# A change to a kernel

A Trainium2 kernel in Tile for eight cores. Each change is traced through the code before it is run; then its result is given, and at the end why.

## The inputs

From the reference program:

~~~python
D_MODEL = 1024
BATCH = 1
SEQ = 128
DEPTH = 1
DEC_BATCH = 1
DEC_SEQ = 512
PAST_LEN = 128
GRID_W = 64
FFT_GROUPS = 4
FFT_GC = 128
FFT_W = FFT_GROUPS * FFT_GC
SGU_GROUPS = 4
SGU_GC = 128
SGU_W = SGU_GROUPS * SGU_GC
SGU_CHUNK = 128
GLA_H = 4
GLA_DK = 128
GLA_DV = 256
GLA_LR = 16
GLA_GATE_NORM = 16.0
GLA_CHUNK = 64
D_FF = 2816
N_BRANCH = 3
N_ADA = 6
LN_EPS = 1e-5
SPLITS = [FFT_W, SGU_W, SGU_W, GLA_H * GLA_DK, GLA_H * GLA_DK, GLA_H * GLA_DV, GLA_H * GLA_DV, 2 * GLA_LR, N_BRANCH * D_MODEL]
D_IN = sum(SPLITS)
kernel_name = "hybrid_fourier_sgu_gla_diffusion_step"
_first_inputs = setup_float32
_narrow_inputs = setup_float32
~~~

The reference program's inputs, by name, type and shape, before any split over the cores:

~~~text
x_prompt: bfloat16 [1, 128, 1024]
x_sample: bfloat16 [1, 512, 1024]
state_gla: bfloat16 [1, 1, 2, 4, 128, 256]
c: bfloat16 [1, 1024]
c_ctx: bfloat16 [1024]
w_in: bfloat16 [1, 1024, 7712]
b_merge: bfloat16 [1, 3, 1024]
w_fft_out: bfloat16 [1, 512, 1024]
sgu_g: bfloat16 [1, 512]
sgu_ws: bfloat16 [1, 4, 128, 128]
sgu_b: bfloat16 [1, 4, 128]
w_sgu_out: bfloat16 [1, 512, 1024]
gla_w2: bfloat16 [1, 2, 16, 512]
gla_b: bfloat16 [1, 2, 512]
gla_norm_g: bfloat16 [1, 256]
w_gla_out: bfloat16 [1, 1024, 1024]
w_o: bfloat16 [1, 1024, 1024]
ln1_g: bfloat16 [1, 1024]
ln1_b: bfloat16 [1, 1024]
w_ada: bfloat16 [1, 1024, 6144]
b_ada: bfloat16 [1, 6144]
w_up: bfloat16 [1, 1024, 5632]
w_dw: bfloat16 [1, 3, 3, 2816]
b_dw: bfloat16 [1, 2816]
w_down: bfloat16 [1, 2816, 1024]
ln2_g: bfloat16 [1, 1024]
ln2_b: bfloat16 [1, 1024]
~~~

## The kernel

This version passes the check below. Parts that the changes do not touch are left out, as marked.

~~~python
import numpy as np
import concourse.bass as bass
from concourse import mybir
from concourse.libnrt import PhysicalAddress, get_dma_mask_from_physical, logical_to_physical_core_id
ALL = ("core_a", "core_b", "hbm")
PAIR = ("core_a", "core_b")
G8 = [list(range(8))]
BF = mybir.dt.bfloat16
F32 = mybir.dt.float32
A = mybir.AluOpType
ACT = mybir.ActivationFunctionType
EPS = 1e-5
ALPHA = 2.0 ** 0.25
I32 = mybir.dt.int32
def input_shard_spec():
    return {
        "x_prompt": (None, ALL, None),
        "x_sample": (None, ALL, None),
        "c": (None, ALL),
        "c_ctx": (ALL,),
        "w_ada": (None, ALL, None),
        "sgu_ws": (None, PAIR, None, None),
# ... lines 23 to 33 left out
def _consts(b16):
# ... lines 35 to 69 left out
    for k in range(16):
        oh[k, k, :] = 1.0
    return cc, cs, dft, dfp, rsel, oh
def kernel(tc, ins, outs):
    nc = tc.nc
# ... lines 75 to 77 left out
    def pin(r):
        prev = last.get(r.ins.engine)
        if prev is not None:
            tc.add_manual_dep(
                r.ins, prev, mybir.DependencyInfo(mybir.DependencyClass.NoSync, mybir.DependencyReason.DATA), reason="program order")
        last[r.ins.engine] = r.ins.name
        return r
    class Ordered:
        def __init__(self, eng):
            self.eng = eng
        def __getattr__(self, name):
            f = getattr(self.eng, name)
            def call(*a, **k):
                return pin(f(*a, **k))
            return call
    v_, s_, g_, t_ = [Ordered(e) for e in (nc.vector, nc.scalar, nc.gpsimd, nc.tensor)]
    cc_np, cs_np, dft_np, dfp_np, rsel_np, oh_np = _consts(b16)
    cc_d = nc.inline_tensor(cc_np.astype(b16), name="c_misc")
    cs_d = nc.inline_tensor(cs_np.astype(b16), name="c_cs")
    dft_d = nc.inline_tensor(dft_np.astype(b16), name="c_dft")
    dfp_d = nc.inline_tensor(dfp_np.astype(b16), name="c_dfp")
    rsel_d = nc.inline_tensor(rsel_np.astype(b16), name="c_rsel")
    oh_d = nc.inline_tensor(oh_np.astype(b16), name="c_oh")
    xp = ins["x_prompt"]
    xs = ins["x_sample"]
    w_in = ins["w_in"]
    w_ada = ins["w_ada"]
    with tc.sbuf_pool(name="sb", bufs=1) as sb, tc.psum_pool(name="ps", bufs=1) as ps:
        share = dict(
            xnr="R10b", xT0="ocs", xn0="R2f", ocr="R10b", yr="R10b", hT="R10c", part="R10c",
            w_uas="ada2", w_ugs0="w_vv", w_ugs1="S0", h2pr="R2h", rmr1="R8a", dft="R8a", dg="R8a", afr="R5c", h2r0="R5c", ubr="R5d", h2r1="R5d",
            eP0="E0", gel0="E0", eP1="E1", gel1="E1", eN0="E2", gel2="E2", eN1="E3", act0="E3", qT="E4", act1="E4", kT="E5", act2="E5", sm0="sm0", tr="E8", nrm="nrm", ors="E8", rc="E9", mT="E9", fT="E6", afs="E6", o2="E7", ubs="E7",
            w_g0="R2h", w_os0="R2h", w_g1="R2i", w_os1="R2i", w_r="R2j", gb10="R2j", w_f="R2k", gb11="R2k",
            ada1="R4a", ap_="R4a",
            W0="R5a", x1="R5a", W1="R5b", cacc="R5b",
            w_q="R2a", rmr2="R2a", xn2="R2a", w_k="R2b", yo="R2b", m1="R2c", rg="R2d", m2="R2d", accb="R2d",
            sp="R2e", m3="R2e", xs1="R2f",
        )
        def T(shape, dt, name):
            return sb.tile(shape, dt, name=name, tag=share.get(name, name))
        def big(name):
            return ps.tile([128, 1024], F32, tag="big", bufs=2, name=name)
        def sm(name, dt=F32):
            return ps.tile([128, 512] if dt == F32 else [128, 1024], dt, tag="sm", bufs=4, name=name)
        def act(out, in_, func, **k):
            return s_.activation(out, in_, func, **k)
        flight = []
        def ld(dst, src, after=None, limit=3.0):
            r = pin(nc.sync.dma_start(out=dst, in_=src))
            n = dst.dtype_size() if hasattr(dst, "dtype_size") else 2
            row = dst.shape[-1] * n
            tot = n
            for e in dst.shape:
                tot *= e
            est = tot / (330.0 if row >= 512 else 180.0) / 1000.0
            dep, ahead = None, 0.0
            for prev, e in reversed(flight):
# ... lines 135 to 138 left out
            for d in (dep, after):
                if d is not None:
                    tc.add_manual_dep(
                        r.ins, d.ins.name,
                        mybir.DependencyInfo(mybir.DependencyClass.Sync, mybir.DependencyReason.DATA), reason="load order")
            flight.append((r, est))
            return r
        def wcols(dst, w, col, n, k0=0, k1=8, **k):
            ld(dst, w[0, 128 * k0:128 * k1, bass.ds(col, n)].rearrange("(k p) c -> p k c", p=128), **k)
        eps_t = T([128, 1], F32, "eps_t")
        v_.memset(eps_t[:], EPS)
        mhalf = T([128, 20], F32, "mhalf")
        v_.memset(mhalf[:], -0.5)
        cT = T([128, 2], BF, "cT")
        brow = T([48, 128], BF, "brow")
        cst = T([128, 8, 128], BF, "cst")
        ident = cst[:, 0, :]
        ada1 = T([128, 2048], BF, "ada1")
        xo = T([80, 1024], BF, "xo")
        def first(eng, dst, src):
            pin(eng.dma_start(out=dst, in_=src))
# ... lines 160 to 162 left out
        first(nc.scalar, cT[:, 1:2], ins["c_ctx"][:].rearrange("(p o) -> p o", o=1))
        first(nc.scalar, ident, cc_d[:, 0, :])
        for h in range(2):
            first(nc.sync, ada1[:, 1024 * h:1024 * h + 1024], w_ada[0, :, 1024 * h:1024 * h + 1024])
        warm = T([128, 1], F32, "warm")
        act(warm[:], eps_t[:], ACT.Tanh)
        pid = nc.sync.partition_id()
        pair = pid // 2
# ... lines 171 to 175 left out
        w2t = T([128, 256], BF, "w2t")
        g_.memset(w2t[64:128, :], 0.0)
        vrow = T([4, 128], BF, "vrow")
        CT = (128, 128, 96)
        one_t = T([128, 1], BF, "one_t")
        v_.memset(one_t[:], 1.0)
        def rsqrt_act(dst, var):
            act(dst, var, ACT.Abs_reciprocal_sqrt, bias=eps_t[0:var.shape[0], :])
        def rsqrt_pool(dst, src, pre=1.0):
            v_.tensor_scalar(dst, src, pre, EPS, A.mult, A.add)
            g_.tensor_tensor(dst, dst, mhalf[0:dst.shape[0], 0:dst.shape[1]], A.pow)
        def wide(name, use_big=False):
            if use_big:
                return [(big(name), 0, 640)]
            return [(sm(name + "a"), 0, 512), (sm(name + "b"), 512, 640)]
        def part_of(p, a, b):
            for t, c0, c1 in p:
                if c0 <= a and b <= c1:
                    return t[:, a - c0:b - c0]
            raise AssertionError
        def each(p, f):
            for t, c0, c1 in p:
                f(t[:, 0:c1 - c0], slice(c0, c1))
        def send(col, d, s, sem, **kw):
            inc = col.remote_dma_broadcast_einops(d, s, remote_sem=sem, **kw)
            pin(col.last_trigger)
            return inc
        def exchange(pairs, stream=None, **kw):
            with tc.collective(replica_groups=G8, shared_outs=[d for d, _ in pairs], sems=len(pairs), stream=stream) as col:
                for (d, s), sem in zip(pairs, col.sems):
                    inc = send(col, d, s, sem, **kw)
                    col.wait_inc(sem, inc, acquire=[d])
        def moments(t, name):
            st = T([80, 2, 6], F32, "st_" + name)
            mv = T([80, 2], F32, "mv_" + name)
            for h in range(2):
                v_.bn_stats(st[:, h, :], t[h])
            v_.bn_aggr(mv[:], st[:].rearrange("p a b -> p (a b)"))
            return mv
        mv0 = moments([xo[:, 0:512], xo[:, 512:1024]], "0")
        rs0 = T([80, 1], F32, "rs_0")
        rsqrt_pool(rs0[:], mv0[:, 1:2])
        ce = T([128, 2], F32, "ce")
        act(ce[:], cT[:], ACT.Tanh, scale=0.5)
        csl = T([128, 2], BF, "csl")
        v_.tensor_scalar(ce[:], ce[:], 0.5, 0.5, A.mult, A.add)
        v_.tensor_mul(csl[:], ce[:], cT[:])
        bT = T([128, 48], F32, "bT")
        def mods_mm(adat, nq, name):
            pm = sm("pm_" + name)
            for q in range(nq):
                t_.matmul(pm[:, 2 * q:2 * q + 2], lhsT=adat[:, 128 * q:128 * q + 128], rhs=csl[:], start=True, stop=True)
            mo = T([128, nq, 2], F32, "mo_" + name)
            v_.tensor_copy(mo[:], pm[:, 0:2 * nq].rearrange("p (q c) -> p q c", c=2))
            rmr = T([128, 8, nq, 2], F32, "rmr" + name)
            return mo, rmr
        def mods_sum(rmr, nq, boff, name):
            red = T([128, nq, 2], F32, "rd" + name)
            v_.tensor_reduce(red[:], rmr[:].rearrange("p r q c -> p q c r"), mybir.AxisListType.X, A.add)
            v_.tensor_tensor(red[:], red[:], bT[:, boff:boff + nq].unsqueeze(2).to_broadcast([128, nq, 2]), A.add)
            return red
        xn0 = T([80, 1024], BF, "xn0")
        for h in range(2):
            sl = slice(512 * h, 512 * h + 512)
            v_.tensor_scalar(xn0[:, sl], xo[:, sl], mv0[:, 0:1], rs0[:], A.subtract, A.mult)
        mo1, rmr1 = mods_mm(ada1, 16, "1")
        exchange([(rmr1[:], mo1[:])], repeat="R p q c -> S p R q c")
# ... lines 243 to 306 left out
        for nm, t, j in (("w_sgu_out", w_so, 4), ("w_fft_out", w_fo, 4), ("w_gla_out", w_go, 8)):
# ... lines 308 to 313 left out
        def pmm(p, w, n, k0, k1):
            for k in range(k0, k1):
                for a, b in ((0, 512), (512, 640)):
                    t_.matmul(part_of(p, a, b)[0:n, :], lhsT=w[:, k, :], rhs=hT[:, k, a:b], start=(k == 0), stop=(k == 7))
        def proj(name, w, n=128, use_big=False):
            p = wide(name, use_big)
            pmm(p, w, n, 0, 8)
            return p
        def busy(n, rhs=None):
            pw_ = sm("pw_")
            for _ in range(n):
                t_.matmul(pw_[:, 0:512], lhsT=ident, rhs=cst[:, 0:4, :].rearrange("p a b -> p (a b)") if rhs is None else rhs, start=True, stop=True)
# ... lines 326 to 345 left out
        def vproj(b, mid=None):
            p_v = sm("p_v%d" % b)
            n = 2 if b < 2 else 1
            for i in range(2 * b, 2 * b + n):
                for k in range(8):
                    t_.matmul(p_v[:, 192 * (i % 2):192 * (i % 2) + 192], lhsT=hT[:, k, 128 * i:128 * i + 128], rhs=w_vv[:, k, :], start=(k == 0), stop=(k == 7))
                if mid is not None and i == 2 * b:
                    mid()
            v_.tensor_copy(vvg[:, 2 * b:2 * b + n, :], p_v[:, 0:192 * n].rearrange("p (t f) -> p t f", f=192))
# ... lines 355 to 381 left out
        def ktrans(d):
            pk = sm("pkt", BF)
            for i in range(5):
                t_.transpose(pk[:, 128 * i:128 * i + 128], kg[d][:, 128 * i:128 * i + 128], ident)
            kt_ = T([128, 5, 128], BF, "kgt%d" % d)
            v_.tensor_copy(kt_[:], pk[:, 0:640].rearrange("p (i c) -> p i c", i=5))
            kgt.append(kt_)
# ... lines 389 to 398 left out
        def qgate(d):
            qg.append(T([128, 640], BF, "qg%d" % d))
            v_.tensor_mul(qg[d][:], qT[:], eP[d][:])
        S = [T([128, 10, 128], BF, "S%d" % d) for d in range(2)]
        W = [T([128, 10, 128], F32, "W%d" % d) for d in range(2)]
# ... lines 404 to 422 left out
        def state(d, c, pc):
            if d == 0:
                act(S[d][:, c, :], W[d][:, pc, :], ACT.Copy, scale=dec[d][:, pc:pc + 1])
            else:
                g_.tensor_scalar(S[d][:, c, :], W[d][:, pc, :], dec[d][:, pc:pc + 1], 0.0, A.mult, A.add)
        def scan(n):
            for d in range(2):
                c = n if d == 0 else 7 - n
                o = 512 * (c % 2) + 128 * (c // 2)
                u = pU[d][:, o:o + 128]
                if n == 0:
                    v_.tensor_tensor(W[d][:, c, :], u, s0[:, d, :], A.add)
                else:
                    pc = c - 1 if d == 0 else c + 1
                    state(d, c, pc)
                    v_.scalar_tensor_tensor(W[d][:, c, :], W[d][:, pc, :], dec[d][:, pc:pc + 1], u, A.mult, A.add)
        def intra(d):
            pA = wide("pA%d" % d)
            for i in range(5):
                sl = slice(128 * i, 128 * i + 128)
                t_.matmul(part_of(pA, 128 * i, 128 * i + 128), lhsT=kg[d][:, sl], rhs=qg[d][:, sl], start=True, stop=True)
            return pA
        def mask(d, pA):
            a_ = T([128, 640], BF, "am%d" % d)
            each(pA, lambda p, sl: v_.tensor_tensor(
                a_[:, sl].rearrange("p (i c) -> p i c", c=128), p.rearrange("p (i c) -> p i c", c=128),
                cst[:, 3 + d, :].unsqueeze(1).to_broadcast([128, (sl.stop - sl.start) // 128, 128]), A.mult))
            am.append(a_)
        tg = []
        def gate(n, p_g=None, k0=0):
            p_g = wide("p_g%d" % n) if p_g is None else p_g
            pmm(p_g, w_g[n], 128, k0, 8)
            t = T([128, 640], BF, "tg%d" % n)
            each(p_g, lambda p, sl: act(t[:, sl], p, ACT.Tanh, scale=0.5, bias=vecT[:, n:n + 1]))
            tg.append(t)
# ... lines 458 to 488 left out
        wdT = T([128, 3, 10], F32, "wdT")
        pw = sm("pw", BF)
        t_.transpose(pw[:, 0:128], wsg[:], ident)
        for ct in range(3):
# ... lines 493 to 504 left out
        for ct in range(3):
# ... lines 506 to 521 left out
        CUT = ((0, 384), (384, 640))
# ... lines 523 to 552 left out
        def rowgate(n, c, gr):
            pb = big("pb%d%d" % (n, c))
            for k in range(8):
                t_.matmul(pb[:, 128 * k:128 * k + 128], lhsT=oh[:, 8 * c + k, :], rhs=gr[:], start=True, stop=True)
            return pb
        def rowgate_c(n, off):
            gc = T([128, 2, 8], BF, "gc%d" % n)
            v_.tensor_copy(gc[:], rm2[:, off:off + 8, :].rearrange("p k c -> p c k"))
            return gc
        def rowgate_t(gcs):
            pg = sm("pgT", BF)
            for n, gc in enumerate(gcs):
                t_.transpose(pg[0:16, 128 * n:128 * n + 128], gc[:].rearrange("p c k -> p (c k)"), ident)
            return [pg[0:16, 128 * n:128 * n + 128] for n in range(len(gcs))]
        def rowgate_r(n, pg, mul):
            gr = T([16, 128], BF, "gr%d" % n)
            v_.tensor_scalar_mul(gr[:], pg, mul)
            return gr
        rm2 = mods_sum(rmr2, 32, 16, "2")
        gc1, gc2 = rowgate_c(0, 0), rowgate_c(1, 24)
        for i in range(5):
            v_.tensor_scalar(vg[:, i, :], vg[:, i, :], vmv[:, i, 0:1], vrs[:, i:i + 1], A.subtract, A.mult)
        gate(0)
        act(uT[:], ul[0:64, :], ACT.Gelu_apprx_tanh)
        vn = T([128, 5, 64], BF, "vn")
        v_.tensor_tensor(vn[:], vg[:], sgg[:].unsqueeze(1).to_broadcast([128, 5, 64]), A.mult)
        pg1, pg2 = rowgate_t([gc1, gc2])
        gr1, gr2 = rowgate_r(0, pg1, 0.5), rowgate_r(1, pg2, 1.0)
        p_m = big("p_m")
        for i in range(5):
            sl = slice(128 * i, 128 * i + 128)
            t_.matmul(p_m[0:64, sl], lhsT=vn[:, i, :], rhs=wsT[:], start=(i % 4 == 0), stop=False, skip_group_check=True)
        for i, n in ((0, 4), (4, 1)):
            t_.matmul(
                p_m[0:64, 128 * i:128 * i + 128 * n], lhsT=cst[0:1, 5, 0:64], rhs=sgb[0:1, :].unsqueeze(1).to_broadcast([1, n, 128]),
                start=False, stop=True, skip_group_check=True)
        s4 = T([128, 4, 5], F32, "s4")
        rst = T([128, 4, 5], F32, "rst")
        ss4 = ssr[:].rearrange("p (h s) i -> p h s i", s=2)
        v_.tensor_tensor(s4[:], ss4[:, :, 0, :], ss4[:, :, 1, :], A.add)
        rsqrt_pool(rst[:].rearrange("p h i -> p (h i)"), s4[:].rearrange("p h i -> p (h i)"), 1.0 / 256)
        ubs = T([64, 640], BF, "ubs")
        u_sent = v_.tensor_tensor(ubs[:], p_m[0:64, 0:640], uT[:], A.mult)
        ubr = T([128, 4, 640], BF, "ubr")
        exchange([(ubr[:], ubs[:])], "v", repeat="R (p m) f -> S (R p) m f", sizes=dict(m=4))
# ... lines 598 to 601 left out
        for d in range(2):
            b = 9 if d == 0 else 8
            g_.tensor_scalar(fin[:, d, :], W[d][:, b, :], dec[d][:, b:b + 1], 0.0, A.mult, A.add)
        lnv = {}
        for nm in ("ln1_g", "ln1_b", "ln2_g", "ln2_b"):
            lnv[nm] = T([80, 1024], BF, nm)
            ld(lnv[nm][:], ins[nm][0:1, :].to_broadcast([80, 1024]), after=u_sent)
        w_ua = T([128, 8, 352], BF, "w_ua")
        w_ug = T([128, 8, 352], BF, "w_ug")
        for w, off in ((w_ua, 0), (w_ug, 2816)):
            for h in range(2):
                wcols(w[:, 4 * h:4 * h + 4, :], ins["w_up"], pid * 352 + off, 352, 4 * h, 4 * h + 4)
        w_dn = T([128, 3, 1024], BF, "w_dn")
        for ct in range(3):
            ld(w_dn[0:CT[ct], ct, :], ins["w_down"][0, 128 * ct:128 * ct + CT[ct], :])
        def yout(name, w, src, nk, cuts, use_big=False):
            p = wide(name, use_big)
            for a, b in cuts:
                for j in range(nk):
                    t_.matmul(part_of(p, a, b), lhsT=w[:, j, :], rhs=src[:, j, a:b], start=(j == 0), stop=(j == nk - 1))
            return p
        def owned(f, t, a, b):
            if a >= 512:
                f(t[:, a:b], slice(a, b), lambda x: x)
            else:
                f(t[:, 0:512].rearrange("p (i s j) -> p s i j", i=4, s=8)[:, a // 64:b // 64], slice(a, b), lambda x: x.rearrange("p (s i j) -> p s i j", i=4, j=16))
        m1 = T([128, 640], BF, "m1")
        m2 = T([128, 640], BF, "m2")
# ... lines 630 to 637 left out
        def out_rows(c):
            v_.tensor_mul(w_os[c][:], w_o[:], rowgate(0, c, gr1)[:, :])
        out_rows(0)
        p_g = wide("p_g2")
        pmm(p_g, w_g[2], 128, 0, 4)
        p_b = big("p_b")
        for i in range(5):
            t_.matmul(p_b[:, 128 * i:128 * i + 128], lhsT=rsb[:, i, :], rhs=ident, start=True, stop=True)
        ors = T([128, 640], BF, "ors")
        act(ors[:], p_b[:, 0:640], ACT.Copy)
        def rescale(n):
            c0, c1 = CUT[n]
            for eng, m0, m1_ in ((g_, 6, 8), (v_, 0, 6)):
                o = ocr[:, m0:m1_, c0:c1]
                eng.tensor_tensor(o, o, ors[:, c0:c1].unsqueeze(1).to_broadcast([128, m1_ - m0, c1 - c0]), A.mult)
        rescale(0)
        rescale(1)
# ... lines 655 to 658 left out
        def scaled(g, k):
            return w_ugs[k // 4][:, k % 4, :] if g else w_uas[:, k, :]
        for k in range(8):
            act(scaled(0, k), w_ua[:, k, :], ACT.Copy, scale=sc2[:, k, 0:1])
        ya = yout("ya", w_fo, afr, 4, ((0, 512), (512, 640)))
        each(ya, lambda p, sl: v_.scalar_tensor_tensor(m1[:, sl], tg[0][:, sl], 1.0, p, A.add, A.mult))
        yb = yout("yb", w_so, ubr, 4, ((0, 512), (512, 640)))
        each(yb, lambda p, sl: v_.scalar_tensor_tensor(m2[:, sl], tg[1][:, sl], 1.0, p, A.add, A.mult))
        v_.tensor_tensor(m1[:], m1[:], m2[:], A.add)
        def base(p, x):
            for h in range(2):
                t_.matmul(p[h][0:80, :], lhsT=ident[0:80, 0:80], rhs=x[:, 512 * h:512 * h + 512], start=True, stop=False)
            return p
        for a, b in ((0, 384), (384, 512), (512, 640)):
            yc = (big if a == 0 else sm)("yc%d" % a)
            for j in range(8):
                t_.matmul(yc[:, 0:b - a], lhsT=w_go[:, j, :], rhs=ocr[:, j, a:b], start=(j == 0), stop=(j == 7))
            v_.scalar_tensor_tensor(m3[:, a:b], tg[2][:, a:b], 1.0, yc[:, 0:b - a], A.add, A.mult)
            owned(lambda d, sl, o: v_.tensor_tensor(d, o(m3[:, sl]), o(m1[:, sl]), A.add), mT, a, b)
            if a == 384:
                p_x = base([sm("p_x0"), sm("p_x1")], xo)
        x1s = T([80, 1024], BF, "xs1")
        pds = {}
        def start(nm, g, hs, new, partial):
            for h in hs:
                t = new("pd_%s%d%d" % (nm, g[0], h))
                for n, i in enumerate(g):
                    pds[i, h] = t[:, 512 * n:512 * n + 512]
            for h in hs:
                for i in g:
                    partial(pds[i, h], i, h, 0)
        def rscatter(nm, stream, p, steps, partial, middle):
            part = T([128, 5, 1024], BF, "part")
            rsv = T([128, 5, 1024], BF, "rsv")
            with tc.collective(replica_groups=G8, shared_outs=[rsv[:]], sems=5, stream=stream) as col:
                for g, hs, new in steps:
                    if new is not None:
                        start(nm, g, hs, new, partial)
                        continue
                    for i in g:
                        for h in range(2):
                            partial(pds[i, h], i, h, 1)
                    for i in g:
                        v_.tensor_copy(part[:, i, 0:512], pds[i, 0])
                        act(part[:, i, 512:1024], pds[i, 1], ACT.Copy)
                        inc = send(col, rsv[:, i, :], part[:, i, :], col.sems[i], rearrange="R (S j) n -> S (R j) n", sizes=dict(j=16))
                        col.wait_inc(col.sems[i], inc, acquire=[rsv[:, i, :]])
                tc.hold_ready_signals(G8, col.last_trigger.ins)
            p = middle(p)
            for i in range(5):
                for h in range(2):
                    t_.matmul(p[h][0:80, :], lhsT=rsel[:, i, :], rhs=rsv[:, i, 512 * h:512 * h + 512], start=False, stop=(i == 4))
            return [t[0:80, :] for t in p]
        def partial1(p, i, h, part):
            if part == 0:
                t_.matmul(p, lhsT=mT[:, 128 * i:128 * i + 128], rhs=w_os[i // 4][:, 512 * h:512 * h + 512], start=True, stop=True)
        yr = T([128, 5, 1024], BF, "yr")
        def middle1(p):
            for k in range(8):
                v_.tensor_scalar_mul(scaled(1, k), w_ug[:, k, :], sc2[:, k, 0:1])
            busy(3)
            return p
        B2 = (0, 1)
        p_x = rscatter("p_x", "r", p_x, (
            ((0,), B2, sm), ((1, 2), B2, big), ((0,), B2, None), ((3,), B2, sm), ((1, 2), B2, None),
            ((4,), B2, big), ((3,), B2, None), ((4,), B2, None)), partial1, middle1)
        PT = ((3, 4, 5), (1, 3, 4, 5), (3, 4, 5))
        dg = T([128, 3, 9, 128], BF, "dg")
        for ct in range(3):
            n = CT[ct]
            for tp in PT[ct]:
                g_.tensor_scalar(dg[0:n, ct, tp, 0:n], ident[0:n, 0:n], wdT[0:n, ct, tp:tp + 1], 0.0, A.mult, A.add)
        ap_ = T([128, 3, 10, 66], BF, "ap_")
        pp_ = T([128, 3, 130], BF, "pp_")
        g_.memset(ap_[:], 0.0)
        g_.memset(pp_[:], 0.0)
        class Affine:
            def __init__(self, p, gname, bname, name, out):
                self.p, self.g, self.b, self.name, self.out = p, lnv[gname], lnv[bname], name, out
                self.mv = moments(p, name)
                self.nrm = T([80, 1024], BF, "nrm")
                self.nm = T([80, 1], F32, "nm_" + name)
                self.rs = T([80, 1], F32, "rs_" + name)
                self.nb = T([80, 1], F32, "nb_" + name)
                rsqrt_act(self.rs[:], self.mv[:, 1:2])
            def neg(self):
                v_.tensor_scalar_mul(self.nm[:], self.mv[:, 0:1], -1.0)
                act(self.nb[:], self.nm[:], ACT.Copy, scale=self.rs[:])
                act(self.nrm[:, 512:1024], self.p[1], ACT.Identity, scale=self.rs[:], bias=self.nb[:])
            def one(self, c, n):
                sl = slice(c, c + n)
                v_.scalar_tensor_tensor(self.nrm[:, sl], self.p[0][:, sl], self.mv[:, 0:1], self.g[:, sl], A.subtract, A.mult)
            def two(self, c, n):
                sl = slice(c, c + n)
                v_.scalar_tensor_tensor(self.out[:, sl], self.nrm[:, sl], self.rs[:], self.b[:, sl], A.mult, A.add)
            def mul(self, c, n):
                sl = slice(c, c + n)
                v_.tensor_tensor(self.nrm[:, sl], self.nrm[:, sl], self.g[:, sl], A.mult)
            def add(self, c, n):
                sl = slice(c, c + n)
                v_.tensor_tensor(self.out[:, sl], self.nrm[:, sl], self.b[:, sl], A.add)
        x1 = T([80, 1024], BF, "x1")
        f1 = Affine(p_x, "ln1_g", "ln1_b", "a", x1)
        f1.neg()
        f1.one(0, 512)
        f1.two(0, 512)
        f1.mul(512, 512)
        st2 = T([80, 2, 6], F32, "st_b")
        v_.bn_stats(st2[:, 0, :], x1[:, 0:512])
        f1.add(512, 512)
        v_.bn_stats(st2[:, 1, :], x1[:, 512:1024])
        mv2 = T([80, 2], F32, "mv_b")
        rs2 = T([80, 1], F32, "rs_b")
        v_.bn_aggr(mv2[:], st2[:].rearrange("p a b -> p (a b)"))
        gb2 = []
        for c in range(2):
            gb2.append(T([128, 1024], BF, "gb1%d" % c))
            act(gb2[c][:], rowgate(1, c, gr2)[:, :], ACT.Copy)
        p_h = sm("p_h")
        for ct in range(3):
            for g, w in enumerate((w_ua, w_ug)):
                for k in range(8):
                    t_.matmul(
                        p_h[0:CT[ct], 2 * ct + g:2 * ct + g + 1], lhsT=w[:, k, 128 * ct:128 * ct + CT[ct]], rhs=shb[:, k:k + 1],
                        start=(k == 0), stop=(k == 7))
        shift = T([128, 6], F32, "shift")
        act(shift[:, 0:4], p_h[:, 0:4], ACT.Copy)
        act(shift[0:96, 4:6], p_h[0:96, 4:6], ACT.Copy)
        rsqrt_act(rs2[:], mv2[:, 1:2])
        xn2 = T([80, 1024], BF, "xn2")
        for h in range(2):
            sl = slice(512 * h, 512 * h + 512)
            v_.tensor_scalar(xn2[:, sl], x1[:, sl], mv2[:, 0:1], rs2[:], A.subtract, A.mult)
        h2 = [T([128, 4, 64], BF, "h2%d" % h) for h in range(2)]
        h2r = [T([128, 8, 4, 64], BF, "h2r%d" % h) for h in range(2)]
        thp = T([128, 8, 16], BF, "thp")
        h2p = T([128, 8, 16], BF, "h2p")
        h2pr = T([128, 8, 8, 16], BF, "h2pr")
        with tc.collective(replica_groups=G8, shared_outs=[h2r[0][:], h2r[1][:], h2pr[:]], sems=3) as col:
            pv = []
            for h in range(2):
                pt2 = sm("pt2", BF)
                for k in range(4):
                    t_.transpose(pt2[:, 80 * k:80 * k + 80], xn2[:, 512 * h + 128 * k:512 * h + 128 * k + 128], ident[0:80, 0:80])
                pv.append(pt2[:, 0:320].rearrange("p (k t) -> p k t", k=4))
            v_.tensor_copy(h2[0][:], pv[0][:, :, 0:64])
            act(h2[1][:], pv[1][:, :, 0:64], ACT.Copy)
            act(x1s[:], x1[:], ACT.Copy, scale=ALPHA)
            for h in range(2):
                v_.tensor_tensor(
                    thp[:, 4 * h:4 * h + 4, :], pv[h][:, :, 64:80], sc2[:, 4 * h:4 * h + 4, 1].unsqueeze(2).to_broadcast([128, 4, 16]), A.mult)
            v_.tensor_tensor(h2p[:], thp[:], rm2[:, 8:16, 1].unsqueeze(2).to_broadcast([128, 8, 16]), A.add)
            for sem, d, x in zip(col.sems, (h2r[0], h2r[1], h2pr), (h2[0], h2[1], h2p)):
                inc = send(col, d[:], x[:], sem, repeat="R p k f -> S p R k f")
                col.wait_inc(sem, inc, acquire=[d[:]])
            tc.hold_ready_signals(G8, col.last_trigger.ins, stream="s")
        def up(p, g, ct, k0, k1):
            n = CT[ct]
            for k in range(k0, k1):
                r = h2r[k // 4][:, :, k % 4, :]
                if g:
                    r = r.rearrange("p s (i j) -> p i s j", i=4)
                t_.matmul(
                    part_of(p, 0, 512)[0:n, :], lhsT=scaled(g, k)[:, 128 * ct:128 * ct + n], rhs=r,
                    start=(k == 0), stop=(k == 7))
        def upp(p, g, ct):
            n = CT[ct]
            for k in range(8):
                t_.matmul(
                    part_of(p, 512, 640)[0:n, :], lhsT=(w_ua, w_ug)[g][:, k, 128 * ct:128 * ct + n], rhs=h2pr[:, :, k, :],
                    start=(k == 0), stop=(k == 7))
        fir = T([128, 2, 8, 128], BF, "fir")
        exchange([(fir[:], fin[:])], "s", repeat="R p d v -> S p d R v")
        for d in range(2):
            nc.sync.dma_start(
                out=outs[2][0, 0, d, :, :, :].rearrange("h k v -> k h v"),
                in_=fir[:, d, :, :].rearrange("p (h s) v -> p h (s v)", s=2))
        busy(7)
        w_ds = [w_dn, T([128, 3, 1024], BF, "w_ds1")]
        for c in (1, 0):
            for q in range(3):
                g_.tensor_tensor(w_ds[c][0:CT[q], q, :], w_dn[0:CT[q], q, :], gb2[c][0:CT[q], :], A.mult)
        for i in range(5):
            g_.memset(yr[:, i, :], 0.0)
        actv, gel = [], []
        cacc = T([128, 2, 512], F32, "cacc")
        accb = T([128, 2, 512], BF, "accb")
        p_ua, p_ug = {}, {}
        def padded(ct):
            n = CT[ct]
            act(ap_[0:n, ct, 1:9, 1:65], part_of(p_ua[ct], 0, 512)[0:n].rearrange("p (r c) -> p r c", r=8), ACT.Identity, bias=shift[0:n, 2 * ct:2 * ct + 1])
            act(pp_[0:n, ct, 1:129], part_of(p_ua[ct], 512, 640)[0:n], ACT.Copy)
        def shifted(ct, tp):
            dy, dx = tp // 3, tp % 3
            return ap_[0:CT[ct], ct, dy:dy + 8, dx:dx + 64]
        def taps(ct, middle=None):
            n = CT[ct]
            todo = [tp for tp in range(9) if tp not in PT[ct]]
            acc = cacc[0:n, ct % 2, :].rearrange("p (r c) -> p r c", r=8)
            for q, tp in enumerate(todo):
                w = wdT[0:n, ct, tp:tp + 1]
                if q == 0:
                    v_.tensor_scalar_mul(acc, shifted(ct, tp), w)
                else:
                    d = acc if q < len(todo) - 1 else accb[0:n, ct % 2, :].rearrange("p (r c) -> p r c", r=8)
                    v_.scalar_tensor_tensor(d, shifted(ct, tp), w, acc, A.mult, A.add)
                if q == 2 and middle is not None:
                    middle()
        def conv(ct, between=None):
            n = CT[ct]
            p_c = wide("p_c%d" % ct)
            for q, tp in enumerate(PT[ct]):
                t_.matmul(part_of(p_c, 0, 512)[0:n, :], lhsT=dg[0:n, ct, tp, 0:n], rhs=shifted(ct, tp), start=(q == 0), stop=False)
            for dx in range(3):
                t_.matmul(part_of(p_c, 512, 640)[0:n, :], lhsT=dg[0:n, ct, 3 + dx, 0:n], rhs=pp_[0:n, ct, dx:dx + 128], start=(dx == 0), stop=(dx == 2))
            if between is not None:
                between()
            t_.matmul(part_of(p_c, 0, 512)[0:n, :], lhsT=ident[0:n, 0:n], rhs=accb[0:n, ct % 2, :], start=False, stop=True)
            gel.append(T([128, 640], BF, "gel%d" % ct))
            actv.append(T([128, 640], BF, "act%d" % ct))
            act(gel[ct][0:n, 0:512].rearrange("p (i s j) -> p s i j", i=4, s=8),
                part_of(p_c, 0, 512)[0:n].rearrange("p (s i j) -> p s i j", s=8, i=4), ACT.Gelu_apprx_tanh, bias=wdT[0:n, ct, 9:10])
            act(gel[ct][0:n, 512:640], part_of(p_c, 512, 640)[0:n], ACT.Gelu_apprx_tanh, bias=wdT[0:n, ct, 9:10])
        def glu(ct):
            n = CT[ct]
            v_.scalar_tensor_tensor(
                actv[ct][0:n, 0:512], part_of(p_ug[ct], 0, 512)[0:n], shift[0:n, 2 * ct + 1:2 * ct + 2], gel[ct][0:n, 0:512], A.add, A.mult)
            v_.tensor_tensor(actv[ct][0:n, 512:640], gel[ct][0:n, 512:640], part_of(p_ug[ct], 512, 640)[0:n], A.mult)
        p_ua[0], p_ug[0], p_ua[1] = wide("p_ua0"), wide("p_ug0", True), wide("p_ua1")
        up(p_ua[0], 0, 0, 0, 4)
        up(p_ug[0], 1, 0, 0, 4)
        up(p_ua[1], 0, 1, 0, 2)
        up(p_ua[0], 0, 0, 4, 8)
        upp(p_ua[0], 0, 0)
        padded(0)
        taps(0)
        up(p_ug[0], 1, 0, 4, 8)
        upp(p_ug[0], 1, 0)
        up(p_ua[1], 0, 1, 2, 8)
        upp(p_ua[1], 0, 1)
        padded(1)
        p_ug[1] = wide("p_ug1", True)
        up(p_ug[1], 1, 1, 0, 8)
        upp(p_ug[1], 1, 1)
        conv(0)
        taps(1, lambda: glu(0))
        p_ua[2] = wide("p_ua2")
        up(p_ua[2], 0, 2, 0, 8)
        upp(p_ua[2], 0, 2)
        padded(2)
        conv(1)
        taps(2, lambda: glu(1))
        p_ug[2] = wide("p_ug2", True)
        up(p_ug[2], 1, 2, 0, 8)
        upp(p_ug[2], 1, 2)
        def partial2(p, i, h, part):
            sl = slice(512 * h, 512 * h + 512)
            for ct in ((0, 1), (2,))[part]:
                n = CT[ct]
                t_.matmul(p, lhsT=actv[ct][0:n, 128 * i:128 * i + 128], rhs=w_ds[i // 4][0:n, ct, sl], start=(ct == 0), stop=(ct == 2))
        conv(2, lambda: start("p_y", (0,), B2, sm, partial2))
        glu(2)
        act(warm[:], eps_t[:], ACT.Abs_reciprocal_sqrt)
        p_y = rscatter("p_y", "r", None, (
            ((1, 2), (0,), big), ((3,), B2, sm), ((0,), B2, None), ((1, 2), (1,), big), ((1, 2), B2, None),
            ((4,), B2, sm), ((3,), B2, None), ((4,), B2, None)), partial2, lambda p: base([sm("p_y0"), sm("p_y1")], x1s))
        yo = T([80, 1024], BF, "yo")
        f2 = Affine(p_y, "ln2_g", "ln2_b", "c", yo)
        f2.one(0, 256)
        f2.neg()
        f2.two(0, 256)
        f2.one(256, 256)
        f2.two(256, 256)
        f2.mul(512, 256)
        f2.mul(768, 256)
        f2.add(512, 256)
        f2.add(768, 256)
        with tc.collective(replica_groups=G8, shared_outs=[yr[:]], sems=4) as col:
            for arm in tc.SwitchCoreId([mybir.EngineType.Pool], n=128):
                r = arm.logical % 8
                first_core = logical_to_physical_core_id(arm.logical - r, arm.node_id_4)
                pa = PhysicalAddress.from_phys(first_core, node_id=arm.node_id_4)
                mask_of = [
                    get_dma_mask_from_physical(logical_to_physical_core_id(arm.logical - r + q, arm.node_id_4), first_core) for q in range(8)]
                for h in range(4):
                    c = slice(256 * h, 256 * h + 256)
                    for d, sl in ((yr[64 * (r % 2):64 * (r % 2) + 64, r // 2, c], slice(0, 64)), (yr[16 * r:16 * r + 16, 4, c], slice(64, 80))):
                        col.remote_dma(d, yo[sl, c], remote_sem=col.sems[h], pid=pa.pnc, routing_id=pa.rid, dma_engine_mask=mask_of[r])
                if r == 0:
                    for h in range(4):
                        col.wait_inc(col.sems[h], 2 * sum(bin(m).count("1") for m in mask_of), acquire=[yr[:, :, 256 * h:256 * h + 256]])
        for h in range(4):
            c = slice(256 * h, 256 * h + 256)
            (nc.scalar if h % 2 else nc.sync).dma_start(out=outs[1][0, :, c].rearrange("(i p) d -> p i d", p=128), in_=yr[:, 0:4, c])
            (nc.sync if h % 2 else nc.scalar).dma_start(out=outs[0][0, :, c], in_=yr[:, 4, c])
~~~

## The check

Each version is built for the chip and then run in the instruction-level simulator with its race detector on. The run must end, and the outputs must be finite and agree with the reference within bounds. A version can fail by a data race, a semaphore race, a deadlock, NaN or inf, wrong values, a read of memory that it has not written, or a refusal by the build. The simulator fills memory that was never written with NaN and refuses most reads of bytes that still belong to an earlier tile. Tile gives a tile its slot at its first write; tiles of one tag take their slots in the order in which the code first writes them, while other ready work may be reordered; a deadlock over slots is found when the kernel is built.

## Change 1, to the kernel above

~~~diff
--- before.py
+++ after.py
@@ -109,7 +109,7 @@
             eP0="E0", gel0="E0", eP1="E1", gel1="E1", eN0="E2", gel2="E2", eN1="E3", act0="E3", qT="E4", act1="E4", kT="E5", act2="E5", sm0="sm0", tr="E8", nrm="nrm", ors="E8", rc="E9", mT="E9", fT="E6", afs="E6", o2="E7", ubs="E7",
             w_g0="R2h", w_os0="R2h", w_g1="R2i", w_os1="R2i", w_r="R2j", gb10="R2j", w_f="R2k", gb11="R2k",
             ada1="R4a", ap_="R4a",
-            W0="R5a", x1="R5a", W1="R5b", cacc="R5b",
+            W0="R5a", x1="R5a", W1="R5b", cacc="R5b", pacc="R5a",
             w_q="R2a", rmr2="R2a", xn2="R2a", w_k="R2b", yo="R2b", m1="R2c", rg="R2d", m2="R2d", accb="R2d",
             sp="R2e", m3="R2e", xs1="R2f",
         )
@@ -687,7 +687,7 @@
             for h in hs:
                 for i in g:
                     partial(pds[i, h], i, h, 0)
-        def rscatter(nm, stream, p, steps, partial, middle):
+        def rscatter(nm, stream, p, steps, partial, middle, gates=None):
             part = T([128, 5, 1024], BF, "part")
             rsv = T([128, 5, 1024], BF, "rsv")
             with tc.collective(replica_groups=G8, shared_outs=[rsv[:]], sems=5, stream=stream) as col:
@@ -699,7 +699,10 @@
                         for h in range(2):
                             partial(pds[i, h], i, h, 1)
                     for i in g:
-                        v_.tensor_copy(part[:, i, 0:512], pds[i, 0])
+                        if gates is None:
+                            v_.tensor_copy(part[:, i, 0:512], pds[i, 0])
+                        else:
+                            v_.tensor_tensor(part[:, i, 0:512], pds[i, 0], gates[i // 4][:, 0:512], A.mult)
                         act(part[:, i, 512:1024], pds[i, 1], ACT.Copy)
                         inc = send(col, rsv[:, i, :], part[:, i, :], col.sems[i], rearrange="R (S j) n -> S (R j) n", sizes=dict(j=16))
                         col.wait_inc(col.sems[i], inc, acquire=[rsv[:, i, :]])
@@ -722,11 +725,12 @@
         p_x = rscatter("p_x", "r", p_x, (
             ((0,), B2, sm), ((1, 2), B2, big), ((0,), B2, None), ((3,), B2, sm), ((1, 2), B2, None),
             ((4,), B2, big), ((3,), B2, None), ((4,), B2, None)), partial1, middle1)
-        PT = ((3, 4, 5), (1, 3, 4, 5), (3, 4, 5))
+        PT = ((), (), (3, 4, 5))
+        GT = ((), (0, 1, 2), (0, 1, 2, 6))
         dg = T([128, 3, 9, 128], BF, "dg")
         for ct in range(3):
             n = CT[ct]
-            for tp in PT[ct]:
+            for tp in (3, 4, 5):
                 g_.tensor_scalar(dg[0:n, ct, tp, 0:n], ident[0:n, 0:n], wdT[0:n, ct, tp:tp + 1], 0.0, A.mult, A.add)
         ap_ = T([128, 3, 10, 66], BF, "ap_")
         pp_ = T([128, 3, 130], BF, "pp_")
@@ -781,10 +785,16 @@
                     t_.matmul(
                         p_h[0:CT[ct], 2 * ct + g:2 * ct + g + 1], lhsT=w[:, k, 128 * ct:128 * ct + CT[ct]], rhs=shb[:, k:k + 1],
                         start=(k == 0), stop=(k == 7))
+        busy(8)
         shift = T([128, 6], F32, "shift")
         act(shift[:, 0:4], p_h[:, 0:4], ACT.Copy)
         act(shift[0:96, 4:6], p_h[0:96, 4:6], ACT.Copy)
         rsqrt_act(rs2[:], mv2[:, 1:2])
+        w_ds = T([128, 2, 3, 512], BF, "w_ds")
+        def gated(c, q):
+            g_.tensor_tensor(w_ds[0:CT[q], c, q, :], w_dn[0:CT[q], q, 512:1024], gb2[c][0:CT[q], 512:1024], A.mult)
+        gated(0, 0)
+        gated(0, 1)
         xn2 = T([80, 1024], BF, "xn2")
         for h in range(2):
             sl = slice(512 * h, 512 * h + 512)
@@ -804,6 +814,7 @@
             v_.tensor_copy(h2[0][:], pv[0][:, :, 0:64])
             act(h2[1][:], pv[1][:, :, 0:64], ACT.Copy)
             act(x1s[:], x1[:], ACT.Copy, scale=ALPHA)
+            act(warm[:], eps_t[:], ACT.Gelu_apprx_tanh)
             for h in range(2):
                 v_.tensor_tensor(
                     thp[:, 4 * h:4 * h + 4, :], pv[h][:, :, 64:80], sc2[:, 4 * h:4 * h + 4, 1].unsqueeze(2).to_broadcast([128, 4, 16]), A.mult)
@@ -833,13 +844,7 @@
             nc.sync.dma_start(
                 out=outs[2][0, 0, d, :, :, :].rearrange("h k v -> k h v"),
                 in_=fir[:, d, :, :].rearrange("p (h s) v -> p h (s v)", s=2))
-        busy(7)
-        w_ds = [w_dn, T([128, 3, 1024], BF, "w_ds1")]
-        for c in (1, 0):
-            for q in range(3):
-                g_.tensor_tensor(w_ds[c][0:CT[q], q, :], w_dn[0:CT[q], q, :], gb2[c][0:CT[q], :], A.mult)
-        for i in range(5):
-            g_.memset(yr[:, i, :], 0.0)
+        busy(6)
         actv, gel = [], []
         cacc = T([128, 2, 512], F32, "cacc")
         accb = T([128, 2, 512], BF, "accb")
@@ -851,77 +856,102 @@
         def shifted(ct, tp):
             dy, dx = tp // 3, tp % 3
             return ap_[0:CT[ct], ct, dy:dy + 8, dx:dx + 64]
+        pacc = T([128, 2, 512], F32, "pacc")
+        def rows8(t, ct):
+            return t[0:CT[ct], ct % 2, :].rearrange("p (r c) -> p r c", r=8)
+        def pool_taps(ct):
+            acc = rows8(pacc, ct)
+            for q, tp in enumerate(GT[ct]):
+                w = wdT[0:CT[ct], ct, tp:tp + 1]
+                if q == 0:
+                    g_.tensor_scalar(acc, shifted(ct, tp), w, 0.0, A.mult, A.add)
+                else:
+                    g_.scalar_tensor_tensor(acc, shifted(ct, tp), w, acc, A.mult, A.add)
         def taps(ct, middle=None):
-            n = CT[ct]
-            todo = [tp for tp in range(9) if tp not in PT[ct]]
-            acc = cacc[0:n, ct % 2, :].rearrange("p (r c) -> p r c", r=8)
+            todo = [tp for tp in range(9) if tp not in PT[ct] + GT[ct]]
+            acc = rows8(cacc, ct)
             for q, tp in enumerate(todo):
-                w = wdT[0:n, ct, tp:tp + 1]
-                if q == 0:
+                w = wdT[0:CT[ct], ct, tp:tp + 1]
+                if q == 0 and not GT[ct]:
                     v_.tensor_scalar_mul(acc, shifted(ct, tp), w)
                 else:
-                    d = acc if q < len(todo) - 1 else accb[0:n, ct % 2, :].rearrange("p (r c) -> p r c", r=8)
-                    v_.scalar_tensor_tensor(d, shifted(ct, tp), w, acc, A.mult, A.add)
+                    d = rows8(accb, ct) if q == len(todo) - 1 and PT[ct] else acc
+                    v_.scalar_tensor_tensor(d, shifted(ct, tp), w, rows8(pacc, ct) if q == 0 else acc, A.mult, A.add)
                 if q == 2 and middle is not None:
                     middle()
-        def conv(ct, between=None):
-            n = CT[ct]
-            p_c = wide("p_c%d" % ct)
-            for q, tp in enumerate(PT[ct]):
-                t_.matmul(part_of(p_c, 0, 512)[0:n, :], lhsT=dg[0:n, ct, tp, 0:n], rhs=shifted(ct, tp), start=(q == 0), stop=False)
-            for dx in range(3):
-                t_.matmul(part_of(p_c, 512, 640)[0:n, :], lhsT=dg[0:n, ct, 3 + dx, 0:n], rhs=pp_[0:n, ct, dx:dx + 128], start=(dx == 0), stop=(dx == 2))
-            if between is not None:
-                between()
-            t_.matmul(part_of(p_c, 0, 512)[0:n, :], lhsT=ident[0:n, 0:n], rhs=accb[0:n, ct % 2, :], start=False, stop=True)
+        for ct in range(3):
             gel.append(T([128, 640], BF, "gel%d" % ct))
             actv.append(T([128, 640], BF, "act%d" % ct))
-            act(gel[ct][0:n, 0:512].rearrange("p (i s j) -> p s i j", i=4, s=8),
-                part_of(p_c, 0, 512)[0:n].rearrange("p (s i j) -> p s i j", s=8, i=4), ACT.Gelu_apprx_tanh, bias=wdT[0:n, ct, 9:10])
-            act(gel[ct][0:n, 512:640], part_of(p_c, 512, 640)[0:n], ACT.Gelu_apprx_tanh, bias=wdT[0:n, ct, 9:10])
+        def gelu(ct, x):
+            act(gel[ct][0:CT[ct], 0:512].rearrange("p (i s j) -> p s i j", i=4, s=8),
+                x.rearrange("p (s i j) -> p s i j", s=8, i=4), ACT.Gelu_apprx_tanh, bias=wdT[0:CT[ct], ct, 9:10])
         def glu(ct):
             n = CT[ct]
             v_.scalar_tensor_tensor(
                 actv[ct][0:n, 0:512], part_of(p_ug[ct], 0, 512)[0:n], shift[0:n, 2 * ct + 1:2 * ct + 2], gel[ct][0:n, 0:512], A.add, A.mult)
             v_.tensor_tensor(actv[ct][0:n, 512:640], gel[ct][0:n, 512:640], part_of(p_ug[ct], 512, 640)[0:n], A.mult)
-        p_ua[0], p_ug[0], p_ua[1] = wide("p_ua0"), wide("p_ug0", True), wide("p_ua1")
+        p_ua[0], p_ua[1] = wide("p_ua0"), wide("p_ua1")
         up(p_ua[0], 0, 0, 0, 4)
-        up(p_ug[0], 1, 0, 0, 4)
-        up(p_ua[1], 0, 1, 0, 2)
+        up(p_ua[1], 0, 1, 0, 4)
         up(p_ua[0], 0, 0, 4, 8)
         upp(p_ua[0], 0, 0)
         padded(0)
         taps(0)
-        up(p_ug[0], 1, 0, 4, 8)
-        upp(p_ug[0], 1, 0)
-        up(p_ua[1], 0, 1, 2, 8)
+        gated(0, 2)
+        up(p_ua[1], 0, 1, 4, 8)
         upp(p_ua[1], 0, 1)
         padded(1)
-        p_ug[1] = wide("p_ug1", True)
-        up(p_ug[1], 1, 1, 0, 8)
-        upp(p_ug[1], 1, 1)
-        conv(0)
-        taps(1, lambda: glu(0))
-        p_ua[2] = wide("p_ua2")
+        pool_taps(1)
+        p_ua[2] = wide("p_ua2", True)
         up(p_ua[2], 0, 2, 0, 8)
         upp(p_ua[2], 0, 2)
         padded(2)
-        conv(1)
-        taps(2, lambda: glu(1))
-        p_ug[2] = wide("p_ug2", True)
+        pool_taps(2)
+        for q in range(3):
+            gated(1, q)
+        def clear(a, b):
+            for i in range(a, b):
+                act(yr[:, i, :], cst[:].rearrange("p a b -> p (a b)"), ACT.Copy, scale=0.0)
+        clear(0, 2)
+        gelu(0, cacc[0:CT[0], 0, :])
+        p_ug[0] = wide("p_ug0", True)
+        up(p_ug[0], 1, 0, 0, 8)
+        upp(p_ug[0], 1, 0)
+        p_c = big("p_c")
+        for ct in range(3):
+            n = CT[ct]
+            for dx in range(3):
+                t_.matmul(
+                    p_c[0:n, 128 * ct:128 * ct + 128], lhsT=dg[0:n, ct, 3 + dx, 0:n], rhs=pp_[0:n, ct, dx:dx + 128], start=(dx == 0), stop=(dx == 2))
+        for ct in range(3):
+            n = CT[ct]
+            act(gel[ct][0:n, 512:640], p_c[0:n, 128 * ct:128 * ct + 128], ACT.Gelu_apprx_tanh, bias=wdT[0:n, ct, 9:10])
+        clear(2, 5)
+        p_ug[1] = wide("p_ug1")
+        up(p_ug[1], 1, 1, 0, 8)
+        upp(p_ug[1], 1, 1)
+        taps(1, lambda: glu(0))
+        gelu(1, cacc[0:CT[1], 1, :])
+        p_ug[2] = wide("p_ug2")
         up(p_ug[2], 1, 2, 0, 8)
         upp(p_ug[2], 1, 2)
+        taps(2)
+        glu(1)
         def partial2(p, i, h, part):
-            sl = slice(512 * h, 512 * h + 512)
             for ct in ((0, 1), (2,))[part]:
                 n = CT[ct]
-                t_.matmul(p, lhsT=actv[ct][0:n, 128 * i:128 * i + 128], rhs=w_ds[i // 4][0:n, ct, sl], start=(ct == 0), stop=(ct == 2))
-        conv(2, lambda: start("p_y", (0,), B2, sm, partial2))
+                t_.matmul(p, lhsT=actv[ct][0:n, 128 * i:128 * i + 128], rhs=w_ds[0:n, i // 4, ct, :] if h else w_dn[0:n, ct, 0:512], start=(ct == 0), stop=(ct == 2))
+        n = CT[2]
+        for q, tp in enumerate(PT[2]):
+            t_.matmul(p_c[0:n, 512:1024], lhsT=dg[0:n, 2, tp, 0:n], rhs=shifted(2, tp), start=(q == 0), stop=False)
+        start("p_y", (0,), B2, sm, partial2)
+        t_.matmul(p_c[0:n, 512:1024], lhsT=ident[0:n, 0:n], rhs=accb[0:n, 0, :], start=False, stop=True)
+        gelu(2, p_c[0:n, 512:1024])
         glu(2)
         act(warm[:], eps_t[:], ACT.Abs_reciprocal_sqrt)
         p_y = rscatter("p_y", "r", None, (
-            ((1, 2), (0,), big), ((3,), B2, sm), ((0,), B2, None), ((1, 2), (1,), big), ((1, 2), B2, None),
-            ((4,), B2, sm), ((3,), B2, None), ((4,), B2, None)), partial2, lambda p: base([sm("p_y0"), sm("p_y1")], x1s))
+            ((1, 2), (0,), big), ((1, 2), (1,), big), ((0,), B2, None), ((3,), B2, sm), ((1, 2), B2, None),
+            ((4,), B2, sm), ((3,), B2, None), ((4,), B2, None)), partial2, lambda p: base([sm("p_y0"), sm("p_y1")], x1s), gb2)
         yo = T([80, 1024], BF, "yo")
         f2 = Affine(p_y, "ln2_g", "ln2_b", "c", yo)
         f2.one(0, 256)
~~~

### Trace

1. The diff in order, without judgement.
 - `share` gains `pacc="R5a"`, after W0 and x1.
 - `rscatter` gains `gates`. With gates, DVE writes `part[:, i, 0:512]` as PSUM times `gates[i // 4]`.
 - `PT` shrinks to (3,4,5) for ct 2 only, `GT` names taps for Pool, and `dg` is built for taps 3, 4, 5 of every ct.
 - `busy(8)` follows p_h (tag sm). `w_ds` becomes [128,2,3,512], written by `gated` on Pool.
 - A Gelu on `warm` sits in the h2 collective.
 - The old w_ds block and the Pool memset of yr go. `busy(7)` becomes `busy(6)`.
 - New are `pacc`, `pool_taps`, another `taps`, `gelu`, `clear` (ACT writes yr from cst) and the big tile `p_c`. The up projections are reordered, and `partial2` reads w_dn for h=0.
 - The second rscatter's steps are reordered, with gates `gb2`.

2. Does pacc fit R5a without overwriting a live tile? W0 is 10·128·4 = 5120 bytes, x1 is 2048 and pacc is 2·512·4 = 4096, so the slot does not grow. The last readers of x1 are the `xn2` loop and `act(x1s[:], x1[:], ...)`. The first write of pacc is in `pool_taps(1)`, later in code than both, and Tile makes it wait for x1's release. `base` reads x1s, not x1. The new w_ds is 2·3·512·2 = 6144 bytes, as w_ds1 was (3·1024·2). Closed.

3. Is each tap applied exactly once, from the right buffer?
 - ct 0: todo is 0..8. Trip q=0 is `tensor_scalar_mul` into cacc[0]. PT[0] is empty, so all later trips stay in cacc[0], the last one q=8. `gelu(0, cacc[0:CT[0], 0, :])` reads it.
 - ct 1: Pool puts taps 0, 1, 2 into pacc[1]. DVE takes 3..8, and q=0 reads `rows8(pacc, ct)`, index 1. Trip q=2 runs glu(0); q=5 leaves the sum in cacc[1]. gelu(1) reads cacc[1].
 - ct 2: Pool puts 0, 1, 2, 6 into pacc[0]. DVE takes 7 into cacc[0], then 8 into accb[0]. PE adds 3, 4, 5 and accb[0] through ident.
 
 Each ct covers nine taps. The overwrite of cacc[0] by taps(2) follows gelu(0)'s read, a tracked WAR that Tile orders. The slices of wdT and ap_ are those already written by earlier lines.

4. Are the Pool operands legal? `g_.scalar_tensor_tensor(acc, shifted, w, acc, ...)` has only SBUF operands, which matters because GpSimd cannot reach PSUM. Every operand starts at partition 0. Each trip reads what the same core wrote in the same 16 partitions, and Tile supplies the semaphore for the dependency. The Trainium skill does not list this form for Pool and does not refuse it. Its pointer scalar is of the kind that `g_.tensor_scalar` already takes. A residual doubt about the builder remains.

5. Can p_c go wrong in PSUM? Columns 0:384 lie in bank 0 as three groups, each closed at dx=2 before the next opens. The Trainium skill's PSUM page states that a first matmul clears bits over the bank, not data, so finished columns of ct 0 and 1 survive. Columns 512:1024 are bank 1: three taps, then p_y's matmuls in other banks, then ident with stop. No other group opens in bank 1 meanwhile. ACT reads of bank 0 are kept apart from same-bank PE writes by Tile. Rows 0:96 for ct 2 match writer and reader.

6. Do the PSUM slots deadlock? For big, first writes run p_ua2 (X), p_ug0 (Y), p_c (X, after padded(2)), group (1,2) h0 (Y, after glu(0)), and (1,2) h1 (X, after gelu(2)). gelu(2) needs p_c's ident matmul, which PE issues before rscatter begins. For sm:
 - p_ua0a, p_ua1a, p_ua0b, p_ua1b take 0..3, freed by padded(0) and padded(1).
 - p_ug1a, b take 0, 2 and p_ug2a, b take 1, 3.
 - p_y (0,) takes 0, 2 after glu(1), which needs gelu(1) and p_ug1, both independent of p_y.
 - Group 3 takes 1, 3 after glu(2). Group 4 takes 0, 2 after group 0's copies, and base takes 1, 3 after group 3's copies.
 
 No wait points forward in any queue.

7. Could the pinned queues cross? DVE's glu(0), inside taps(1), needs the p_c gelus on ACT. ACT reaches them after padded(2) and gelu(0). gelu(0) needs taps(0), ahead of taps(1) on DVE. PE's p_ug0 and p_c come before p_ug1. Pool's pool_taps(1) needs padded(1) and x1's release. ACT's `clear(2, 5)` waits for nothing later. `busy(8)` takes an sm slot beside p_h while p_x was already read by f1, and the two pt2 tiles can follow. Closed.

8. Is the gate applied correctly? Formerly w_ds[c] was w_dn times gb2[c], a factor per output column. `rowgate` multiplies a one-hot lhsT, constant over m, so gb2 has the same row on all partitions, and a column factor commutes with the sum over CT. For h=0, raw `w_dn[..., 0:512]` is used and DVE multiplies by `gates[i // 4][:, 0:512]`: 0 for i=0..3 and 1 for i=4. For h=1, `w_ds[0:n, i // 4, ct, :]` holds columns 512:1024 already gated, and ACT copies. No half is gated twice, since w_dn is no longer overwritten. Only one DVE input is in PSUM. All six gated calls, (0,0), (0,1), (0,2) and (1,0..2), precede partial2. R2j and R2k get no later tenant in `share`.

9. Does yr still hold finite bytes everywhere? `clear(0, 2)` and `clear(2, 5)` write blocks 0..4 on 128 partitions; cst is 8·128 = 1024 wide, matching. Its slot R10b was ocr's, last read by the yc matmuls. A NaN in cst would survive scale 0.0. The load of planes beyond ident is in left-out lines and `_consts` is left out, so planes 6 and 7 cannot be checked here. The remote writes come through the final collective with `shared_outs=[yr[:]]`, which names yr, and the ACT writes precede it in code.

10. Do the remaining pieces hold? gel and act tiles are made earlier, but their slots come at first write; E0..E5 hold earlier values that are dead by then. The `gelu` rearrangement (s=8, i=4, j=16) of 512 columns equals the removed conv's. The Gelu into `warm` reads eps_t, written at the start. p_ua1's k split 0..4 and 4..8 starts and stops once.

11. Weighing: no step leads to a failure. The riskiest new access is ACT's write of yr from all of cst, closed as to coverage by the two `clear` calls, with the cst load unseen. Next is the pacc handover from Pool to DVE, closed by `rows8(pacc, ct) if q == 0`. The forecast is a pass.

Verdict before the run: it passes the check (chance of passing: 84 in 100).

### Result

The version was refused by the build.

~~~text
ValueError: I-1289: Engine Pool is invalid for TensorScalarPtr instruction. Must be DVE. A scalar_tensor_tensor runs only on the Vector engine (DVE), and the compiler refuses the program. Use nc.vector.scalar_tensor_tensor
~~~

## Trying a fix

The message says that a `scalar_tensor_tensor` runs only on DVE, while this one names Pool. The line is `g_.scalar_tensor_tensor(acc, shifted(ct, tp), w, acc, A.mult, A.add)` in `pool_taps`, added by the change. It is issued for taps 1, 2 of ct 1 and 1, 2, 6 of ct 2: five instructions. Step 4 left the form as a doubt only. No other printed `g_` call uses it. The repair here keeps these taps on Pool, so each becomes a `tensor_scalar` product and a `tensor_tensor` add, with scratch between. Plane 1 of `pacc` cannot serve: `pool_taps(2)` precedes `taps(1)`, which still reads that plane. An fp32 scratch of 512 elements takes 2048 bytes, the size of `xn2` in `R2a`, whose last readers are the `pt2` transposes.

~~~diff
--- before.py
+++ after.py
@@ -111,5 +111,5 @@
             ada1="R4a", ap_="R4a",
             W0="R5a", x1="R5a", W1="R5b", cacc="R5b", pacc="R5a",
-            w_q="R2a", rmr2="R2a", xn2="R2a", w_k="R2b", yo="R2b", m1="R2c", rg="R2d", m2="R2d", accb="R2d",
+            w_q="R2a", rmr2="R2a", xn2="R2a", ptap="R2a", w_k="R2b", yo="R2b", m1="R2c", rg="R2d", m2="R2d", accb="R2d",
             sp="R2e", m3="R2e", xs1="R2f",
         )
@@ -858,4 +858,5 @@
             return ap_[0:CT[ct], ct, dy:dy + 8, dx:dx + 64]
         pacc = T([128, 2, 512], F32, "pacc")
+        ptap = T([128, 512], F32, "ptap")
         def rows8(t, ct):
             return t[0:CT[ct], ct % 2, :].rearrange("p (r c) -> p r c", r=8)
@@ -867,5 +868,7 @@
                     g_.tensor_scalar(acc, shifted(ct, tp), w, 0.0, A.mult, A.add)
                 else:
-                    g_.scalar_tensor_tensor(acc, shifted(ct, tp), w, acc, A.mult, A.add)
+                    prod = ptap[0:CT[ct], :].rearrange("p (r c) -> p r c", r=8)
+                    g_.tensor_scalar(prod, shifted(ct, tp), w, 0.0, A.mult, A.add)
+                    g_.tensor_tensor(acc, acc, prod, A.add)
         def taps(ct, middle=None):
             todo = [tp for tp in range(9) if tp not in PT[ct] + GT[ct]]
~~~

Both replacement forms already occur on Pool, in the `dg` loop and in `rescale`. The scratch adds no space: 2048 bytes after `xn2` in the same tag, and no later printed tenant. The sum stays fp32. Pool's new waits are on the earlier transposes and its own results, so no cycle appears. The remaining risk is a second fault that the refusal hid, likely in the PSUM slots, space or `cst`. Chance of passing: 82 in 100.

The patched version passed the check.

The run confirms that with the fused call split in two the build accepts the program and the check ends with right outputs; the patched version was not run on a chip. The patch cures the fault. Every tap stays with the engine that `GT` gave it. It gives up the single instruction per later Pool tap, and the one `ptap` makes each product after the first wait for the add before it. No other printed line needs mending.

## Why change 1 failed

The rule that decides comes from the build's message: `scalar_tensor_tensor` has no form on Pool, so legal operands cannot save it. One such call is enough for a refusal.

Before the change these lines were safe because all taps outside `PT` were summed in `taps` through `v_`. Pool had only `tensor_scalar`, `tensor_tensor` and `memset` among its printed `g_` calls, so nothing tested this opcode there.

On a chip. The build refuses this version, so no program exists and nothing reaches a chip.

The trace in hindsight. Step 4 went wrong. It quoted the failing line and checked memory, start partitions and the order of the cores. It then leaned on likeness: the pointer scalar is "of the kind that `g_.tensor_scalar` already takes". A legal operand kind does not make the opcode legal on that engine. The step left a "residual doubt about the builder", yet step 11 said no step leads to a failure and ranked `pacc` only as a handover.

The printed code held a hint: every other `scalar_tensor_tensor` is issued through `v_`, while `g_` otherwise issues only `tensor_scalar`, `tensor_tensor` and `memset`. That is no proof, but it marks the line as the only arithmetic form on Pool without a precedent in the kernel, hence a leading risk. The Trainium skill's VectorE page names the instruction among those whose SBUF inputs' start partitions the back end compares.

Step 3's tap counts hold: nine for each ct, and the patched version keeps them.

To carry over. When a change moves vector work to Pool, check each opcode against that engine as well as its operands: a `scalar_tensor_tensor` is refused there, while a `tensor_scalar` followed by a `tensor_tensor` stood in for it here.
